# A change to a kernel

A Trainium2 kernel in Tile. Each change is traced through the code before it is run; then its result is given, and at the end why.

## The inputs

From the reference program:

~~~python
D_MODEL = 1024
BATCH = 1
SEQ = 1024
DEPTH = 1
DEC_BATCH = 1
DEC_SEQ = 32
PAST_LEN = 512
CHUNK = 64
Q_BLOCK = 128
H_A = 8
NOPE = 64
ROPE = 32
DV = 64
Q_RANK = 384
KV_RANK = 256
ROPE_BASE = 10000.0
H_B = 8
D_HB = 64
D_FF = 2816
CONV_W = 3
EPS = 1e-6
NEG = -1e30
MLA_SCALE = (NOPE + ROPE) ** -0.5
SB_SCALE = D_HB ** -0.5
IN_SPLITS = [int(v) for v in np.cumsum([Q_RANK, KV_RANK, ROPE, H_B * D_HB, H_B * D_HB, H_B * D_HB, D_MODEL])]
N_IN = Q_RANK + KV_RANK + ROPE + 3 * H_B * D_HB + 2 * D_MODEL
kernel_name = "mla_stickbreaking_gated_hybrid_streaming_step"
_drawn_inputs = setup_inputs
def setup_inputs(seed: int = 0) -> dict:
    key = jax.random.key(seed)
    ks = iter(jax.random.split(key, 40))
    nrm = lambda shape, s=1.0: jax.random.normal(next(ks), shape, jnp.float32) * s
    gain = lambda n: 1.0 + nrm((DEPTH, n), 0.05)
    L = DEPTH
    return {
        "x_prompt": nrm((BATCH, SEQ, D_MODEL)),
        "x_sample": nrm((DEC_BATCH, DEC_SEQ, D_MODEL)),
        "cache_mla_ckv": nrm((L, DEC_BATCH, PAST_LEN, KV_RANK)),
        "cache_mla_krope": nrm((L, DEC_BATCH, PAST_LEN, ROPE)),
        "cache_sb_k": nrm((L, DEC_BATCH, PAST_LEN, H_B, D_HB)),
        "cache_sb_v": nrm((L, DEC_BATCH, PAST_LEN, H_B, D_HB)),
        "state_ffn_conv": nrm((L, DEC_BATCH, CONV_W - 1, 2 * D_FF)),
        "c_prompt": nrm((BATCH, D_MODEL)),
        "c_sample": nrm((DEC_BATCH, D_MODEL)),
        "w_ada": nrm((L, D_MODEL, 6 * D_MODEL), D_MODEL ** -0.5),
        "b_ada": nrm((L, 6 * D_MODEL), 0.01),
        "g_pre_mix": gain(D_MODEL),
        "g_post_mix": gain(D_MODEL),
        "g_pre_ffn": gain(D_MODEL),
        "g_post_ffn": gain(D_MODEL),
        "w_in": nrm((L, D_MODEL, N_IN), D_MODEL ** -0.5),
        "g_q_lat": gain(Q_RANK),
        "w_uq": nrm((L, Q_RANK, H_A * (NOPE + ROPE)), Q_RANK ** -0.5),
        "g_kv_lat": gain(KV_RANK),
        "w_uk": nrm((L, KV_RANK, H_A * NOPE), KV_RANK ** -0.5),
        "w_uv": nrm((L, KV_RANK, H_A * DV), KV_RANK ** -0.5),
        "w_proj_a": nrm((L, H_A * DV, D_MODEL), (H_A * DV) ** -0.5),
        "w_proj_b": nrm((L, H_B * D_HB, D_MODEL), (H_B * D_HB) ** -0.5),
        "w_out": nrm((L, D_MODEL, D_MODEL), D_MODEL ** -0.5),
        "w_up": nrm((L, D_MODEL, 2 * D_FF), D_MODEL ** -0.5),
        "conv_w": nrm((L, CONV_W, 2 * D_FF), CONV_W ** -0.5),
        "conv_b": nrm((L, 2 * D_FF), 0.01),
        "w_down": nrm((L, D_FF, D_MODEL), D_FF ** -0.5),
    }
def setup_inputs(seed=0):
    import zlib
    import numpy as np
    out = dict(_drawn_inputs(seed))
    spreads = {}
    factors = {'cache_mla_krope': 2.693, 'b_ada': 3.413, 'g_q_lat': 8.0, 'conv_b': 8.0}
    for name, (base, spread) in spreads.items():
        noise = np.random.default_rng([zlib.crc32(name.encode()), seed]).standard_normal(out[name].shape)
        drawn = base * np.exp(spread * noise) if base else spread * noise
        out[name] = __import__('jax').numpy.asarray(drawn.astype(out[name].dtype))
    for name, factor in factors.items():
        out[name] = (out[name] * factor).astype(out[name].dtype)
    return out
~~~

## The kernel

This version passes the check below. Parts that the changes do not touch are left out, as marked.

~~~python
import numpy as np
from contextlib import ExitStack
import concourse.bass as bass
import concourse.tile as tile
from concourse import mybir
F32 = mybir.dt.float32
F32R = mybir.dt.float32r
BF16 = mybir.dt.bfloat16
AF = mybir.ActivationFunctionType
ALU = mybir.AluOpType
AX = mybir.AxisListType
PSUM = bass.MemoryType.PSUM
DRAM = bass.MemoryType.DRAM
P = 128
D = 1024
KT = 8
TP = 1024
TS = 32
T = TP + TS
NB = 352
PAST = 512
KS = PAST + TS
# ... lines 23 to 28 left out
BIG = 1056
class K:
    def __init__(self, tc, a, ctx):
        self.tc, self.nc, self.a, self.ctx = tc, tc.nc, a, ctx
        self.n = 0
# ... lines 34 to 40 stand in the diff
        return self.tl(self.ps, [P, 512], F32, tag)
    def hi(self, out, in_, scale=1.0):
        self.nc.scalar.activation(out, in_, AF.Identity, scale=scale)
    def lo(self, out, full, hi):
        self.nc.vector.tensor_tensor(out, full, hi.bitcast(F32), ALU.subtract)
    def mm3(self, ps, lh, ll, rh, rl, start, stop):
        m = self.nc.tensor.matmul
        m(ps, lh, rh, start=start, stop=False)
        m(ps, lh, rl, start=False, stop=False)
        m(ps, ll, rh, start=False, stop=stop)
    def wload(self, parts):
        nc = self.nc
        raw = self.tl(self.W, [P, 1024], F32, "wr")
        for c0, n, src, k in parts:
            nc.sync.dma_start(raw[:, c0 : c0 + n].rearrange("p (k c) -> p k c", k=k), src)
        return raw
    def wsplit(self, raw, n=1024):
        h = self.tl(self.W, [P, 1024], F32R, "wh")
        l = self.tl(self.W, [P, 1024], F32R, "wl")
        self.hi(h[:, :n], raw[:, :n])
        self.lo(l[:, :n], raw[:, :n], h[:, :n])
        return h, l
# ... lines 63 to 69 left out
    def sumsq(self, src, rows, pool, tag, width=1024):
# ... lines 71 to 74 left out
    def consts(self):
# ... lines 76 to 79 left out
        self.ps = self.ctx.enter_context(self.tc.tile_pool(name="ps", bufs=2, space=PSUM))
        self.dr = self.ctx.enter_context(self.tc.tile_pool(name="scratch", bufs=1, space=DRAM))
        self.W = self.ctx.enter_context(self.tc.tile_pool(name="w", bufs=2))
        def ct(shape, dt=F32, name="c"):
# ... lines 84 to 97 left out
        self.mq = ct([1, P], BF16)
        nc.vector.memset(self.mq[:, 0:64], 1.0)
        nc.vector.memset(self.mq[:, 64:128], 0.0)
        self.mk64 = ct([1, 64], BF16)
# ... lines 102 to 116 left out
        ps = self.bank("tr")
# ... lines 118 to 125 left out
        ps = self.bank("tr")
# ... lines 127 to 129 left out
    def ada_prep(self, tp):
# ... lines 131 to 134 left out
        sg = self.tl(tp, [16, P], F32, "sg")
        nc.scalar.activation(sg, cr, AF.Exp, scale=-1.0)
        nc.vector.tensor_scalar(sg, sg, 1.0, None, ALU.add)
        nc.vector.reciprocal(sg, sg)
        nc.vector.tensor_tensor(sg, sg, cr, ALU.mult)
        ps = self.bank("tr")
        nc.tensor.transpose(ps[:, :16], sg, self.idt[:16, :16])
        self.cT = self.cp.tile([P, 8, 32], F32, name="cT")
        nc.vector.memset(self.cT, 0.0)
        nc.vector.tensor_copy(self.cT[:, :, 0:2], ps[:, 0:16].rearrange("p (j k) -> p k j", j=2))
        self.gtd = self.dr.tile([2, 2, D], F32, name="gtd")
# ... lines 146 to 163 stand in the diff
            tr = self.bank("tr")
            for c in range(2):
                nc.tensor.transpose(tr[:, c * P : c * P + P], self.acc[:, c * P : c * P + P], self.idt)
            nc.vector.tensor_copy(
                self.adaT[:, v].rearrange("p (j c) e -> p c j e", j=4),
                tr[:, 0:256].rearrange("p (c j r) -> p c j r", c=2, j=4)[:, :, :, 0:2],
            )
            if v in (1, 4):
                self.gain(self.g1 if v == 1 else self.g2, v, 0 if v == 1 else 8)
            if v in (2, 5):
                for j in range(4):
                    nc.gpsimd.dma_start(self.gtd[v // 3, :, j * 256 : j * 256 + 256], self.acc[32 * j : 32 * j + 2])
        del self.ada_todo[:n]
# ... lines 177 to 217 left out
        ps = self.bank("tr")
# ... lines 219 to 222 left out
    def new_H(self):
        self.Hp = self.tc.alloc_tile_pool(name=self.nm("H"), bufs=1, side="right")
        self.Hh = [self.Hp.tile([P, T], F32R, name=self.nm("hh")) for _ in range(KT)]
        self.Hl = [self.Hp.tile([P, T], F32R, name=self.nm("hl")) for _ in range(KT)]
    def stage_h(self):
# ... lines 228 to 230 left out
        with self.tc.tile_pool(name="st_h", bufs=2) as tp, self.tc.tile_pool(name="wada", bufs=8) as wp:
# ... lines 232 to 249 left out
    def mtile(self, wh, wl, xh, xl, blocks, nk, tag="mm"):
        for c0, n in blocks:
# ... lines 252 to 256 left out
    BLK = ((0, NB), (NB, NB), (2 * NB, NB))
    def w_in_tile(self, c0):
        raw = self.wload([(0, 1024, self.a["w_in"][0, :, c0 : c0 + P].rearrange("(k p) c -> p k c", p=P), 8)])
        h, l = self.wsplit(raw)
        v = lambda t: t.rearrange("p (k c) -> p k c", k=8)
        return v(h), v(l)
    def to_natural(self, f, outs, ev):
        nc = self.nc
        for t0 in (0, 4, 8):
            tr = self.bank("tr")
            n = 4 if t0 < 8 else 1
            for j in range(n):
# ... lines 269 to 275 stand in the diff
        Qo = self.tl(self.Sp, [P, TP], F32R, "Q")
        wh, wl = self.w_in_tile(q0)
        for c0, n, ps in self.mtile(wh, wl, self.Hh, self.Hl, self.BLK, KT):
            m = min(n, TP - c0)
            c = slice(c0, c0 + m)
            self.hi(Qe[0:64, c], ps[0:64, :m], 0.125)
            self.hi(Qo[64:128, c], ps[64:128, :m], 0.125)
            st = nc.vector.scalar_tensor_tensor
            st(Qe[64:128, c], ps[0:64, :m], 0.125, Qe[0:64, c].bitcast(F32), ALU.mult, ALU.subtract)
            st(Qo[0:64, c], ps[64:128, :m], 0.125, Qo[64:128, c].bitcast(F32), ALU.mult, ALU.subtract)
            if m < n:
                nc.scalar.mul(self.qsb[:, p], ps[:, m:n], 0.125)
        KHe = self.tl(self.Sp, [P, TP], F32R, "KH")
        KHo = self.tl(self.Sp, [P, TP], F32R, "KH")
        KL = self.tl(self.Sp, [P, TP], F32R, "KL")
        kf = self.tl(self.At, [P, BIG], F32, "big")
        wh, wl = self.w_in_tile(k0)
        for c0, n, ps in self.mtile(wh, wl, self.Hh, self.Hl, self.BLK, KT):
            nc.scalar.copy(kf[:, c0 : c0 + n], ps[:, :n])
        s = slice(0, TP)
        nc.vector.tensor_copy(KHe[0:64, s], kf[0:64, s])
        nc.vector.tensor_copy(KHo[64:128, s], kf[64:128, s])
        self.lo(KL[0:64, s], kf[0:64, s], KHe[0:64, s])
        self.lo(KL[64:128, s], kf[64:128, s], KHo[64:128, s])
        self.hi(KHe[64:128, s], kf[0:64, s])
        self.hi(KHo[0:64, s], kf[64:128, s])
# ... lines 302 to 308 stand in the diff
                    dst = a[f"sb{name}_p"][0, 0, t0 * P : (t0 + n) * P, pc].rearrange("(j r) h d -> r j (h d)", r=P)
                else:
                    dst = a[f"sb{name}_s"][0, 0, :, pc].rearrange("r h d -> r (h d)").unsqueeze(1)
                nc.gpsimd.dma_start(dst, st[:r, : n * P].rearrange("r (j c) -> r j c", j=n))
                if after:
                    after(st, tr, t0, n, r)
            return ev
        self.to_natural(kf, None, ev_out("k"))
        V = self.tl(self.Sp, [P, 8, 2, P], F32R, "V")
        vf = self.tl(self.At, [P, BIG], F32, "big")
        wh, wl = self.w_in_tile(v0)
        for c0, n, ps in self.mtile(wh, wl, self.Hh, self.Hl, self.BLK, KT):
            nc.scalar.copy(vf[:, c0 : c0 + n], ps[:, :n])
        def vsplit(st, tr, t0, n, r):
            if t0 < 8:
                sv = st.rearrange("r (j h d) -> r j h d", j=4, h=2)
                nc.vector.tensor_copy(V[:, t0 : t0 + 4, :, 0:64], sv)
# ... lines 326 to 334 stand in the diff
            rows = slice(64 * h, 64 * h + 64)
            nc.tensor.matmul(ps[:, :n], Q[:, q], KH[:, c0 : c0 + n], start=True, stop=False)
            if last:
                d = i * P - c0
# ... lines 339 to 363 stand in the diff
        np_ = len(pieces)
        mx = self.tl(self.sm, [P, 2], F32, "mx")
        for i, (ps, c0, n) in enumerate(pieces):
            nc.vector.tensor_reduce(mx[:, i : i + 1], ps[:, :n], AX.X, ALU.max, negate=True)
# ... lines 368 to 373 left out
        for i, (ps, c0, n) in enumerate(pieces):
            nc.scalar.activation(B[:, c0 : c0 + n], ps[:, :n], AF.Exp, bias=m, accum_out=sm[:, i : i + 1])
        s = sm[:, 0:1]
        rc = self.tl(self.sm, [P, 1], F32, "rc")
        if np_ == 2:
            nc.vector.tensor_tensor(rc, sm[:, 0:1], sm[:, 1:2], ALU.add)
            s = rc
        ri = self.tl(self.sm, [P, 1], F32, "ri")
# ... lines 382 to 388 stand in the diff
            for i in (2 * u, 2 * u + 1):
                w = (i + 1) * P
                np_ = 1 if w <= 512 else 2
                n = w // np_
                pieces = []
                for j in range(np_):
                    ps = self.tl(self.ps, [P, 512], F32, "s")
                    score(h, ps, i, j * n, max(n, 256), j == np_ - 1)
                    pieces.append((ps, j * n, n))
                at.append(weights(pieces, w))
            pv = self.tl(self.ps, [P, 512], F32, "pv")
            for jb in range(0, 2 * u + 2, 2):
                diag = jb == 2 * u
                tr = self.bank("tr")
                c0 = P if diag else 0
                for s in range(2):
                    b = jb + 1 - s
                    for q in range(2):
                        if b <= 2 * u + q:
                            nc.tensor.transpose(tr[:, (2 * s + q) * P : (2 * s + q + 1) * P],
                                                at[q][:, b * P : b * P + P], self.idt)
                if diag:
                    ph, pl = self.PTd[self.ptd_i % len(self.PTd)]
                    self.ptd_i += 1
                else:
                    ph = self.tl(self.At, [P, 512], F32R, "PTh")
                    pl = self.tl(self.At, [P, 512], F32R, "PTl")
                self.hi(ph[:, c0:], tr[:, c0:])
                self.lo(pl[:, c0:], tr[:, c0:], ph[:, c0:])
# ... lines 418 to 429 stand in the diff
        tr = self.bank("tr")
        for j in range(4):
            nc.tensor.transpose(tr[:, j * P : j * P + P], B[:, j * P : j * P + P], self.idt)
        nc.scalar.copy(PT[:, 0:512], tr)
        tr = self.bank("tr")
        nc.tensor.transpose(tr[:TS, :P], B[:, 512:544], self.idt)
        nc.scalar.copy(PT[:TS, 512:640], tr[:TS, :P])
        return PT
    def pv_sample(self, PT, b, vals, os):
        nc = self.nc
        for pp in range(2):
            pv = self.tl(self.ps, [P, 512], F32, "pv")
            for kt in range(5):
                r = P if kt < 4 else TS
                nc.tensor.matmul(pv[:, :64], vals(kt, pp), PT[:r, kt * P + pp * 64 : kt * P + pp * 64 + 64],
                                 start=kt == 0, stop=kt == 4)
            for h in range(2):
                nc.vector.tensor_copy(os[64 * h : 64 * h + 64, 2 * b + pp, :],
# ... lines 448 to 455 stand in the diff
            nc.vector.tensor_copy(QZ[r, :, 32 * h : 32 * h + 32], self.qsb[r])
        for b in range(2):
            hs = slice(4 * b, 4 * b + 4)
            ck = self.tl(self.At, [P, TP], F32, "A")
# ... lines 460 to 465 stand in the diff
            for pp in range(2):
                tr = self.bank("tr")
                for t in range(4):
                    c = t * 256 + pp * P
                    nc.tensor.transpose(tr[:, t * P : t * P + P], ck[:, c : c + P], self.idt)
                nc.scalar.copy(KT_[pp][:, :PAST], tr)
                nc.vector.tensor_copy(KT_[pp][:, PAST:KS], self.ksb[:, 2 * b + pp])
            pieces = []
            for j in range(2):
                ps = self.tl(self.ps, [P, 512], F32, "s")
                for pp in range(2):
                    c = j * 272
                    r = slice(64 * pp, 64 * pp + 64)
                    nc.tensor.matmul(ps[r, :272], QZ[:, 2 * b + pp], KT_[pp][:, c : c + 272], start=True, stop=j == 0)
                    if j == 1:
                        nc.tensor.matmul(ps[r, :272], self.idb[:, r], self.msk[:, P : P + 272],
                                         start=False, stop=True)
                pieces.append((ps, j * 272, 272))
            B = self.sb_weights(pieces, KS)
            PT = self.ptrans_sample(B)
# ... lines 486 to 492 stand in the diff
        nc = self.nc
# ... lines 494 to 509 stand in the diff
            l = self.At.tile([P, 512], F32R, name=self.nm("ptd"), bufs=1)
            for x in (h, l):
# ... lines 512 to 545 stand in the diff
            nc.vector.tensor_tensor(u, r, r, ALU.mult)
            nc.vector.tensor_tensor(u, u, v, ALU.mult)
            nc.vector.tensor_scalar(u, u, -0.5, 1.5, ALU.mult, ALU.add)
            nc.vector.tensor_tensor(r, r, u, ALU.mult)
            for k, x in enumerate(f):
                y = x[:, c0 : c0 + w]
# ... lines 552 to 571 stand in the diff
                    nc.vector.tensor_copy(x[:, c0 : c0 + n_], ps[:, :n_])
            return f
# ... lines 574 to 580 stand in the diff
                    for k in range(2):
                        x = fc[k][:, (t + j) * P : (t + j) * P + r]
                        nc.tensor.transpose(tr[:r, j * 256 + k * P : j * 256 + k * P + P], x, self.idt)
                nc.scalar.copy(st[:r, : n * 256], tr[:r, : n * 256])
                if t < 8:
                    nc.gpsimd.dma_start(a["ckv_p"][0, 0, t * P : (t + 2) * P].rearrange("(j r) c -> r j c", r=P),
                                        st.rearrange("r (j c) -> r j c", j=2))
                else:
                    nc.gpsimd.dma_start(a["ckv_s"][0, 0], st[:r, :256])
            for k in range(2):
                self.hi(self.CPh[k], fc[k][:, :TP])
                self.lo(self.CPl[k], fc[k][:, :TP], self.CPh[k])
                nc.vector.tensor_copy(self.CN[:, k * TS : k * TS + TS], fc[k][:, TP:T])
# ... lines 594 to 596 left out
        raw = self.wload([(0, 256, a["w_in"][0, :, 640:672].rearrange("(k p) c -> p k c", p=P), 8)])
        h = self.tl(self.W, [P, 1024], F32R, "wh")
        l = self.tl(self.W, [P, 1024], F32R, "wl")
        rv = raw[:, 0:256].rearrange("p (k c) -> p k c", k=8)
        hv, lv = (x.rearrange("p (k c) -> p k c", k=8) for x in (h, l))
        for c in range(2):
# ... lines 603 to 625 stand in the diff
                            st[:, 0:256].rearrange("r (t c) -> r t c", t=8))
        nc.gpsimd.dma_start(a["krope_s"][0, 0], st[:TS, 256:288])
        fq = latent(0, 3)
        self.lat_norm(fq, 16, 384)
# ... lines 630 to 636 stand in the diff
                              a["cache_mla_krope"][0, 0].rearrange("(t p) c -> p t c", p=P))
# ... lines 638 to 676 stand in the diff
            ])
            h = self.tl(self.W, [P, 1024], F32R, "wh")
            l = self.tl(self.W, [P, 1024], F32R, "wl")
            rq = raw[:, 0:576].rearrange("p (k h c) -> p k h c", k=3, h=2)
            hq, lq = (x[:, 0:768].rearrange("p (k h c) -> p k h c", k=3, h=2) for x in (h, l))
            for d0, s0, n in ((0, 0, 96), (96, 80, 16), (112, 64, 16)):
                for e in range(2):
                    self.hi(hq[:, :, e, d0 : d0 + n], rq[:, :, e, s0 : s0 + n])
                    self.lo(lq[:, :, e, d0 : d0 + n], rq[:, :, e, s0 : s0 + n], hq[:, :, e, d0 : d0 + n])
# ... lines 686 to 727 stand in the diff
        KSm = M.tile([P, 4, KS], F32, name="KSm")
        VSm = [M.tile([P, 5, 256], F32, name=f"VSm{i}") for i in range(2)]
        CSh = self.CSh = [M.tile([P, KS], F32R, name=self.nm("CSh")) for _ in range(2)]
        CSl = self.CSl = [M.tile([P, KS], F32R, name=self.nm("CSl")) for _ in range(2)]
        cc = self.tl(self.At, [P, TP], F32, "A")
        nc.sync.dma_start(cc.rearrange("p (t c) -> p t c", t=4),
                          a["cache_mla_ckv"][0, 0].rearrange("(t p) c -> p t c", p=P))
        for k in range(2):
            tr = self.bank("tr")
            for t in range(4):
                nc.tensor.transpose(tr[:, t * P : t * P + P], cc[:, t * 256 + k * P : t * 256 + k * P + P], self.idt)
            self.hi(CSh[k][:, :PAST], tr)
# ... lines 740 to 743 left out
        raw = self.wload([(0, 1024, a["w_uk"][0].rearrange("(k p) c -> p k c", p=P), 2)])
        hk, lk = (x.rearrange("p (k c) -> p k c", k=2) for x in self.wsplit(raw))
        for p in range(4):
            pc = slice(p * P, p * P + P)
            for c0, n, ps in self.mtile(hk[:, :, pc], lk[:, :, pc], CSh, CSl, ((0, 272), (272, 272)), 2):
                nc.scalar.copy(KSm[:, p, c0 : c0 + n], ps[:, :n])
        raw = self.wload([(0, 1024, a["w_uv"][0].rearrange("(k p) c -> p k c", p=P), 2)])
        hv, lv = (x.rearrange("p (k c) -> p k c", k=2) for x in self.wsplit(raw))
        for t in range(5):
            r = P if t < 4 else TS
            tk = slice(t * P, t * P + r)
            ps = self.bank("mm")
            for k in range(2):
# ... lines 757 to 770 stand in the diff
                pieces.append((ps, j * 272, 272))
            PT = self.ptrans_sample(self.mla_weights(pieces, KS))
            def vals(kt, pp):
                r = P if kt < 4 else TS
                return VSm[b][:r, kt, pp * P : pp * P + P]
            self.pv_sample(PT, b, vals, os)
        nc.gpsimd.dma_start(self.oad[:, :, TP:T].rearrange("k p t -> p k t"), os)
        M.release()
    def natural(self, facc, lhs, ws, first, done=None):
        nc = self.nc
        n = 0
        for t in range(8):
            tk = slice(t * P, t * P + P)
# ... lines 784 to 795 left out
    def natural_s(self, facc, lhs, ws, first, done=None):
        nc = self.nc
        ps = self.bank("pv")
        mm = [(x, w) for x, wl in zip(lhs, ws) for w in wl]
# ... lines 800 to 831 left out
    def stage_merge(self):
# ... lines 833 to 835 left out
        E3 = self.tc.alloc_tile_pool(name="mrg3", bufs=2)
        O = self.tc.alloc_tile_pool(name="mrgo", bufs=1, side="right")
        OT = {}
        for nm, d in (("b", self.obd), ("a", self.oad)):
# ... lines 840 to 848 left out
        def nat(done=None):
# ... lines 850 to 857 left out
        for m in range(KT):
            mc = slice(m * P, (m + 1) * P)
            raw = self.wload([(0, 512, a["w_proj_a"][0, :, mc].rearrange("(k p) c -> p k c", p=P), 4),
# ... lines 861 to 883 left out
            raw = self.tl(self.W, [P, D], F32, "wr")
# ... lines 885 to 891 left out
        tmp = self.tl(E3, [P, T], F32, "t")[:, :D]
# ... lines 893 to 918 left out
    def stage_ffn(self):
# ... lines 920 to 922 left out
        F = self.tc.alloc_tile_pool(name="ffn", bufs=2)
        UW = 1060
        YW = 1058
        pend = []
        def up(ch):
            ys = []
            for s in range(2):
                cc = s * NCH + ch
                raw = self.wload([(0, 1024, a["w_up"][0, :, cc * P : cc * P + P].rearrange("(k p) c -> p k c", p=P),
# ... lines 932 to 953 left out
            gh = self.tl(F, [P, TP], F32R, "gh")
            gl = self.tl(F, [P, TP], F32R, "gl")
# ... lines 956 to 959 left out
            raw = self.tl(F, [P, D], F32, "dr")
# ... lines 961 to 973 left out
        tr = self.bank("tr")
        st = self.tl(F, [P, UW], F32, "ue")[:44, :512]
# ... lines 976 to 982 left out
        tmp = self.tl(self.W, [P, D], F32, "wr")
        Gs, tmps, xs = (self.tl(F, [P, 256], F32, g) for g in ("Gs", "tmps", "xs"))
        self.gate_rows(1, "g_post_ffn", G, Gs, tmp, tmps)
        def done(t):
# ... lines 987 to 992 left out
            x = self.tl(F, [P, UW], F32, "ue")[:, :D]
            nc.sync.dma_start(x, self.x1d[t])
            self.post(f, self.rstd(self.sumsq(f, P, F, "y", YW), D, P), G, x)
            nc.gpsimd.dma_start(a["y_p"][0, t * P : t * P + P], f)
        down(N - 1, done)
        F.release()
        F1.release()
        self.Hp.release()
# ... lines 1001 to 1010 stand in the diff
    with ExitStack() as ctx:
        K(tc, a, ctx).run()
_INS = ["x_prompt", "x_sample", "cache_mla_ckv", "cache_mla_krope", "cache_sb_k", "cache_sb_v", "state_ffn_conv",
        "c_prompt", "c_sample", "w_ada", "b_ada", "g_pre_mix", "g_post_mix", "g_pre_ffn", "g_post_ffn", "w_in",
        "g_q_lat", "w_uq", "g_kv_lat", "w_uk", "w_uv", "w_proj_a", "w_proj_b", "w_out", "w_up", "conv_w", "conv_b",
        "w_down"]
_OUTS = [("y_p", (1, TP, D)), ("y_s", (1, TS, D)),
         ("ckv_p", (1, 1, TP, 256)), ("krope_p", (1, 1, TP, 32)), ("sbk_p", (1, 1, TP, 8, 64)),
         ("sbv_p", (1, 1, TP, 8, 64)), ("conv_p", (1, 1, 2, 2 * FF)),
         ("ckv_s", (1, 1, TS, 256)), ("krope_s", (1, 1, TS, 32)), ("sbk_s", (1, 1, TS, 8, 64)),
         ("sbv_s", (1, 1, TS, 8, 64)), ("conv_s", (1, 1, 2, 2 * FF))]
# ... lines 1022 to 1047 left out
    for i, (n, shape) in enumerate(_OUTS):
# ... lines 1049 to 1053 left out
~~~

## The check

Each version is built for the chip and then run in the instruction-level simulator with its race detector on. The run must end, and the outputs must be finite and agree with the reference within bounds. A version can fail by a data race, a semaphore race, a deadlock, NaN or inf, wrong values, a read of memory that it has not written, or a refusal by the build. The simulator fills memory that was never written with NaN and refuses most reads of bytes that still belong to an earlier tile. Tile gives a tile its slot at its first write; tiles of one tag take their slots in the order in which the code first writes them, while other ready work may be reordered; a deadlock over slots is found when the kernel is built.

## Change 1, to the kernel above

~~~diff
--- before.py
+++ after.py
@@ -34,7 +34,7 @@
     def nm(self, s):
         self.n += 1
         return f"{s}_{self.n}"
-    BUFS = {"A": 6, "Q": 3, "big": 3, "t": 6, "gh": 3, "gl": 3, "ada": 1}
+    BUFS = {"A": 5, "QX": 3, "nl": 5, "t": 6, "gh": 3, "gl": 3, "ada": 1}
     def tl(self, pool, shape, dt=F32, tag=None):
         return pool.tile(shape, dt, tag=tag, name=self.nm(tag or "t"), bufs=self.BUFS.get(tag))
     def bank(self, tag):
@@ -146,18 +146,20 @@
         self.ada_todo = [(v, k) for v in range(6) for k in range(KT)]
     def ada_step(self, n, pool, tp):
         nc, a = self.nc, self.a
-        for v, k in self.ada_todo[:n]:
-            if k == 0:
-                self.acc = self.tl(tp, [P, 256], F32, "ada")
+        for i in range(0, n, 2):
+            ps = self.bank("mm")
+            for v, k in self.ada_todo[i : i + 2]:
+                if k == 0:
+                    self.acc = self.tl(tp, [P, 256], F32, "ada")
+                    for j in range(4):
+                        c = v * D + j * 256
+                        nc.sync.dma_start(self.acc[32 * j : 32 * j + 32],
+                                          a["b_ada"][0, c : c + 256].partition_broadcast(32))
+                w = self.tl(pool, [P, D], F32, "wr")
+                nc.sync.dma_start(w, a["w_ada"][0, k * P : (k + 1) * P, v * D : (v + 1) * D])
                 for j in range(4):
-                    c = v * D + j * 256
-                    nc.sync.dma_start(self.acc[32 * j : 32 * j + 32], a["b_ada"][0, c : c + 256].partition_broadcast(32))
-            w = self.tl(pool, [P, D], F32, "wr")
-            nc.sync.dma_start(w, a["w_ada"][0, k * P : (k + 1) * P, v * D : (v + 1) * D])
-            ps = self.bank("mm")
-            for j in range(4):
-                nc.tensor.matmul(ps[32 * j : 32 * j + 32, :256], self.cT[:, k], w[:, j * 256 : j * 256 + 256],
-                                 start=True, stop=True)
+                    nc.tensor.matmul(ps[32 * j : 32 * j + 32, :256], self.cT[:, k], w[:, j * 256 : j * 256 + 256],
+                                     start=k % 2 == 0, stop=k % 2 == 1)
             nc.vector.tensor_tensor(self.acc, self.acc, ps[:, :256], ALU.add)
             if k < KT - 1:
                 continue
@@ -269,7 +271,7 @@
                 r = P if t0 < 8 else TS
                 nc.tensor.transpose(tr[:r, j * P : j * P + P], f[:, (t0 + j) * P : (t0 + j) * P + r], self.idt)
             ev(tr, t0, n, P if t0 < 8 else TS)
-    def sb_pair(self, p):
+    def sb_project(self, p):
         nc, a = self.nc, self.a
         q0, k0, v0 = 672 + p * P, 672 + 512 + p * P, 672 + 1024 + p * P
         Qe = self.tl(self.Sp, [P, TP], F32R, "Q")
@@ -302,7 +304,7 @@
         nc.gpsimd.tensor_copy(self.ksb[:, p], kf[:, TP:T])
         def ev_out(name, after=None):
             def ev(tr, t0, n, r):
-                st = self.tl(self.Sp, [P, 512], F32, "nat")
+                st = self.tl(self.X, [P, 512], F32, "nat")
                 nc.scalar.copy(st[:r, : n * P], tr[:r, : n * P])
                 pc = slice(2 * p, 2 * p + 2)
                 if t0 < 8:
@@ -326,9 +328,11 @@
                 nc.vector.tensor_tensor(V[:, t0 : t0 + 4, :, 64:128], sv,
                                         V[:, t0 : t0 + 4, :, 0:64].bitcast(F32), ALU.subtract)
             else:
-                nc.gpsimd.tensor_copy(self.vsb[:, p * P : p * P + P], st[:r, :P])
+                nc.gpsimd.dma_start(self.vsbd[:, p * P : p * P + P], st[:r, :P])
         self.to_natural(vf, None, ev_out("v", vsplit))
-        o = self.tl(self.At, [P, BIG], F32, "big")
+        return Qe, Qo, KHe, KHo, KL, V
+    def sb_attend(self, p, Qe, Qo, KHe, KHo, KL, V):
+        nc = self.nc
         def score(h, ps, i, c0, n, last):
             q = slice(i * P, (i + 1) * P)
             Q, KH = (Qe, KHe) if h == 0 else (Qo, KHo)
@@ -339,25 +343,23 @@
                 nc.tensor.matmul(ps[:, d : d + P], self.idb, self.msk[:, 0:P], start=False, stop=False)
             nc.tensor.matmul(ps[:, :n], Q[rows, q], KL[rows, c0 : c0 + n], start=False, stop=True)
         for h in range(2):
-            self.attend(h, score, self.sb_weights, V, o)
-        nc.gpsimd.dma_start(self.obd[p, :, 0:TP], o[:, 0:TP])
+            self.attend(h, score, self.sb_weights, lambda b: V[:, b, h], self.obd[p])
     def sb_weights(self, pieces, w):
         nc = self.nc
         A = self.tl(self.At, [P, TP], F32, "A")
-        B = self.tl(self.At, [P, TP], F32, "A")
         for ps, c0, n in pieces:
             c = slice(c0, c0 + n)
             nc.scalar.activation(A[:, c], ps[:, :n], AF.Abs)
             nc.scalar.activation(A[:, c], A[:, c], AF.Exp, scale=-1.0)
             nc.scalar.activation(A[:, c], A[:, c], AF.Ln, bias=1.0)
             nc.vector.scalar_tensor_tensor(A[:, c], ps[:, :n], 0.0, A[:, c], ALU.max, ALU.add)
-        nc.vector.tensor_tensor_scan(B[:, w - 1 :: -1] if w == TP else B[:, :w][:, ::-1], A[:, :w][:, ::-1],
-                                     A[:, :w][:, ::-1], 0.0, ALU.add, ALU.bypass)
+        r = A[:, :w][:, ::-1]
+        nc.vector.tensor_tensor_scan(r, r, r, 0.0, ALU.add, ALU.bypass)
         for ps, c0, n in pieces:
             c = slice(c0, c0 + n)
-            nc.vector.tensor_tensor(B[:, c], ps[:, :n], B[:, c], ALU.subtract)
-        nc.scalar.activation(B[:, :w], B[:, :w], AF.Exp)
-        return B
+            nc.vector.tensor_tensor(A[:, c], ps[:, :n], A[:, c], ALU.subtract)
+        nc.scalar.activation(A[:, :w], A[:, :w], AF.Exp)
+        return A
     def mla_weights(self, pieces, w):
         nc = self.nc
         B = self.tl(self.At, [P, TP], F32, "A")
@@ -382,7 +384,7 @@
         nc.vector.reciprocal(ri, s)
         nc.vector.tensor_scalar(B[:, :w], B[:, :w], ri, None, ALU.mult)
         return B
-    def attend(self, h, score, weights, V, o):
+    def attend(self, h, score, weights, vals, od):
         nc = self.nc
         for u in range(4):
             at = []
@@ -418,12 +420,14 @@
                 for s in range(2):
                     b = jb + 1 - s
                     for j, x in enumerate((ph, pl)):
-                        nc.tensor.matmul(pv[:, :256], V[:, b, h], x[:, s * 256 : s * 256 + 256],
+                        nc.tensor.matmul(pv[:, :256], vals(b), x[:, s * 256 : s * 256 + 256],
                                          start=(jb == 0 and s == 0 and j == 0), stop=(diag and s == 1 and j == 1))
-            tmp = self.tl(self.sm2, [P, 256], F32, "otmp")
+            tmp = self.tl(self.At, [P, 256], F32, "otmp")
+            o = self.tl(self.At, [P, 256], F32, "o")
             r, q = slice(64 * h, 64 * h + 64), slice(64 - 64 * h, 128 - 64 * h)
             nc.scalar.copy(tmp[r], pv[q, :256])
-            nc.vector.tensor_tensor(o[r, u * 256 : u * 256 + 256], pv[r, :256], tmp[r], ALU.add)
+            nc.vector.tensor_tensor(o[r], pv[r, :256], tmp[r], ALU.add)
+            nc.gpsimd.dma_start(od[r, u * 256 : u * 256 + 256], o[r])
     def ptrans_sample(self, B):
         nc = self.nc
         PT = self.tl(self.At, [P, TP], F32, "A")
@@ -448,8 +452,8 @@
                                       pv[64 * h : 64 * h + 64, 32 * h : 32 * h + 32])
     def sb_sample(self):
         nc, a = self.nc, self.a
-        os = self.sm2.tile([P, 4, TS], F32, name=self.nm("os"), tag="os", bufs=1)
-        QZ = self.sm2.tile([P, 4, 64], F32, name=self.nm("QZ"), tag="QZ", bufs=1)
+        os = self.At.tile([P, 4, TS], F32, name=self.nm("os"), tag="os", bufs=1)
+        QZ = self.At.tile([P, 4, 64], F32, name=self.nm("QZ"), tag="QZ", bufs=1)
         nc.vector.memset(QZ, 0.0)
         for h in range(2):
             r = slice(64 * h, 64 * h + 64)
@@ -460,6 +464,8 @@
             nc.sync.dma_start(ck.rearrange("p (t c) -> p t c", t=4),
                               a["cache_sb_k"][0, 0, :, hs].rearrange("(t p) h d -> p t (h d)", p=P))
             cv = self.tl(self.At, [P, BIG], F32, "big")
+            vn = self.tl(self.X, [P, 512], F32, "nat")
+            nc.sync.dma_start(vn[:TS, :256], self.vsbd[:, b * 256 : b * 256 + 256])
             nc.sync.dma_start(cv[:, :TP].rearrange("p (t c) -> p t c", t=4),
                               a["cache_sb_v"][0, 0, :, hs].rearrange("(t p) h d -> p t (h d)", p=P))
             KT_ = [self.tl(self.At, [P, TP], F32, "A") for _ in range(2)]
@@ -486,7 +492,7 @@
             def vals(kt, pp):
                 if kt < 4:
                     return cv[:, kt * 256 + pp * P : kt * 256 + pp * P + P]
-                return self.vsb[:, (2 * b + pp) * P : (2 * b + pp + 1) * P]
+                return vn[:TS, pp * P : pp * P + P]
             self.pv_sample(PT, b, vals, os)
         nc.gpsimd.dma_start(self.obd[:, :, TP:T].rearrange("k p t -> p k t"), os)
     def gates(self, ms):
@@ -494,16 +500,16 @@
         for m in ms:
             wh, wl = self.w_in_tile(2208 + m * P)
             if self.ada_todo:
-                self.ada_step(2, self.W, self.At)
+                self.ada_step(2, self.W, self.X)
             for c0, n, ps in self.mtile(wh, wl, self.Hh, self.Hl, self.BLK, KT):
-                g = self.tl(self.At, [P, 512], F32, "nat")
+                g = self.tl(self.X, [P, 512], F32, "nat")
                 nc.vector.tensor_copy(g[:, :n], ps[:, :n])
                 nc.gpsimd.dma_start(self.gd[m, :, c0 : c0 + n], g[:, :n])
     def att_pools(self):
         nc = self.nc
-        self.sm2 = self.At = self.tc.alloc_tile_pool(name="att", bufs=2)
+        self.At = self.tc.alloc_tile_pool(name="att", bufs=2)
         self.PTd = []
-        z = self.tl(self.sm2, [P, 256], F32, "otmp")[:, :P]
+        z = self.tl(self.At, [P, 256], F32, "otmp")[:, :P]
         nc.vector.memset(z, 0.0)
         for i in range(1):
             h = self.At.tile([P, 512], F32R, name=self.nm("ptd"), bufs=1)
@@ -512,34 +518,45 @@
                 nc.vector.tensor_copy(x[:, 0:P], z)
             self.PTd.append((h, l))
         self.ptd_i = 0
-        self.obd = self.dr.tile([4, P, T], F32, name="obd")
-        self.oad = self.dr.tile([4, P, T], F32, name="oad")
-        self.gd = self.dr.tile([16, P, T], F32, name="gd")
-        self.x1d = self.dr.tile([8, P, D], F32, name="x1d")
-        self.x1s = self.dr.tile([P, 256], F32, name="x1s")
-    def stage_sb(self):
-        S = self.Sp = self.tc.alloc_tile_pool(name="sb", bufs=2)
-        self.qsb = S.tile([P, 4, TS], F32, name="qsb", bufs=1)
-        self.ksb = S.tile([P, 4, TS], F32, name="ksb", bufs=1)
-        self.vsb = S.tile([TS, 512], F32, name="vsb", bufs=1)
+    def scratch(self):
+        d = lambda n, shape, dt=F32: self.dr.tile(shape, dt, name=n)
+        self.obd = d("obd", [4, P, T])
+        self.oad = d("oad", [4, P, T])
+        self.gd = d("gd", [16, P, T])
+        self.x1d = d("x1d", [8, P, D])
+        self.x1s = d("x1s", [P, 256])
+        self.vsbd = d("vsbd", [TS, 512])
+        self.qd = d("qd", [8, 2, P, TP], F32R)
+        self.kd = d("kd", [4, 2, P, TP], F32R)
+        self.vd = d("vd", [8, P, 8, P], F32R)
+    def stage_attention(self):
+        self.att_pools()
+        S = self.Sp = self.tc.alloc_tile_pool(name="sb", bufs=1)
+        self.qsb = self.Y.tile([P, 4, TS], F32, name="qsb")
+        self.ksb = self.Y.tile([P, 4, TS], F32, name="ksb")
         for p in range(4):
-            self.sb_pair(p)
-            self.gates(range(4 * p, 4 * p + 4))
+            t = self.sb_project(p)
+            self.sb_attend(p, *t)
+            for h in range(2):
+                self.mla_attend(2 * p + h)
+            self.gates(range(4 + 3 * p, 7 + 3 * p))
+        self.Sp.release()
         self.sb_sample()
-        self.Sp.release()
+        self.mla_sample(self.QZm, self.QRm)
+        self.At.release()
+        self.Hp.release()
+        self.X.release()
+        self.Y.release()
     def lat_norm(self, f, g0, n):
         nc = self.nc
-        sl = lambda: self.tl(self.At, [P, 512], F32, "nat")[:, :NB]
+        sl = lambda: self.tl(self.Lp, [P, NB], F32, "nl")
         for c0, w in self.BLK:
             ps = self.bank("mm")
-            sq = self.tl(self.At, [P, TP], F32, "A")
-            sq2 = self.tl(self.At, [P, TP], F32, "A")
             for k, x in enumerate(f):
-                d = sq if k < 2 else sq2
-                d = d[:, (k % 2) * 512 : (k % 2) * 512 + w]
+                d = sl()
                 nc.scalar.activation(d, x[:, c0 : c0 + w], AF.Square)
                 nc.tensor.matmul(ps[:, :w], self.ones, d, start=k == 0, stop=k == len(f) - 1)
-            v, r, u = sq[:, :w], sq[:, 512 : 512 + w], sl()
+            v, r, u = sl(), sl(), sl()
             nc.scalar.activation(v, ps[:, :w], AF.Identity, bias=self.epsc, scale=1.0 / n)
             nc.scalar.activation(r, v, AF.Ln)
             nc.scalar.activation(r, r, AF.Exp, scale=-0.5)
@@ -552,20 +569,24 @@
                 nc.vector.scalar_tensor_tensor(y, y, self.gvT[:, g0 + k : g0 + k + 1], r, ALU.mult, ALU.mult)
     def stage_lat(self):
         nc, a = self.nc, self.a
-        L = self.Lp = self.tc.alloc_tile_pool(name="lat", bufs=1)
-        t1 = lambda w, dt=F32R: L.tile([P, w], dt, name=self.nm("lat"))
+        Y = self.Y = self.tc.alloc_tile_pool(name="y", bufs=1)
+        X = self.X = self.tc.alloc_tile_pool(name="x", bufs=2)
+        L = self.Lp = self.tc.alloc_tile_pool(name="lat", bufs=2)
+        t1 = lambda w, dt=F32R: L.tile([P, w], dt, name=self.nm("lat"), bufs=1)
         self.QLh = [t1(T) for _ in range(3)]
         self.QLl = [t1(T) for _ in range(3)]
         self.CPh = [t1(TP) for _ in range(2)]
         self.CPl = [t1(TP) for _ in range(2)]
-        self.CN = t1(2 * TS, F32)
-        self.KR = t1(TP + KS, F32)
-        self.QZm = L.tile([P, 4, 64], F32, name="QZm")
-        self.QRm = L.tile([P, 8, TS], F32, name="QRm")
+        self.KH = Y.tile([P, TP], F32R, name="KHm")
+        self.KLo = Y.tile([P, TP], F32R, name="KLm")
+        self.CN = Y.tile([P, 2 * TS], F32, name="CN")
+        self.KRs = Y.tile([P, KS], F32, name="KRs")
+        self.QZm = Y.tile([P, 4, 64], F32, name="QZm")
+        self.QRm = Y.tile([P, 8, TS], F32, name="QRm")
         def latent(m0, n):
             f = []
             for m in range(m0, m0 + n):
-                x = self.tl(self.At, [P, T], F32, "big")
+                x = self.tl(L, [P, T], F32, "f")
                 f.append(x)
                 wh, wl = self.w_in_tile(m * P)
                 for c0, n_, ps in self.mtile(wh, wl, self.Hh, self.Hl, self.BLK, KT):
@@ -574,7 +595,7 @@
         def ckv_out():
             for t in range(0, 9, 2):
                 tr = self.bank("tr")
-                st = self.tl(self.At, [P, 512], F32, "nat")
+                st = self.tl(X, [P, 512], F32, "nat")
                 r = P if t < 8 else TS
                 n = 2 if t < 8 else 1
                 for j in range(n):
@@ -603,23 +624,22 @@
             for d0, s0, n in ((32 * c, 0, 32), (64 + 32 * c, 16, 16), (80 + 32 * c, 0, 16)):
                 self.hi(hv[:, :, d0 : d0 + n], rv[:, :, s0 : s0 + n])
                 self.lo(lv[:, :, d0 : d0 + n], rv[:, :, s0 : s0 + n], hv[:, :, d0 : d0 + n])
-        KR = self.KR
+        KR = self.tl(L, [P, T], F32, "f")
         for c0, n, ps in self.mtile(hv, lv, self.Hh, self.Hl, self.BLK, KT):
-            tab = self.tl(self.At, [P, TP], F32, "A")
-            ta, tb = tab[:, :512], tab[:, 512:]
-            ct = self.tl(self.At, [P, 512], F32, "nat")
+            ta, tb = (self.tl(L, [P, NB], F32, "nl") for _ in range(2))
+            ct = self.tl(X, [P, 512], F32, "nat")
             nc.sync.dma_start(ct[:, :n], a["k_ropek"][:, c0 : c0 + n])
             nc.vector.tensor_tensor(ta[64:128, :n], ps[0:64, :n], ct[0:64, :n], ALU.mult)
             nc.vector.tensor_tensor(tb[64:128, :n], ps[64:128, :n], ct[64:128, :n], ALU.mult)
-            w = min(n, TP - c0)
-            nc.vector.tensor_tensor(KR[64:128, c0 : c0 + w], ta[64:128, :w], tb[64:128, :w], ALU.add)
-            if w < n:
-                nc.vector.tensor_tensor(KR[64:128, TP + PAST :], ta[64:128, w:n], tb[64:128, w:n], ALU.add)
+            nc.vector.tensor_tensor(KR[64:128, c0 : c0 + n], ta[64:128, :n], tb[64:128, :n], ALU.add)
+        self.hi(self.KH[64:128], KR[64:128, :TP])
+        self.lo(self.KLo[64:128], KR[64:128, :TP], self.KH[64:128])
+        nc.vector.tensor_copy(self.KRs[64:128, PAST:KS], KR[64:128, TP:T])
         tr = self.bank("tr")
         for t in range(9):
-            c, r = (t * P, P) if t < 8 else (TP + PAST, TS)
+            c, r = t * P, P if t < 8 else TS
             nc.tensor.transpose(tr[:r, t * 32 : t * 32 + 32], KR[64:96, c : c + r], self.idt[64:96, 64:96])
-        st = self.tl(self.At, [P, 512], F32, "nat")
+        st = self.tl(X, [P, 512], F32, "nat")
         nc.scalar.copy(st[:, 0:256], tr[:, 0:256])
         nc.scalar.copy(st[:TS, 256:288], tr[:TS, 256:288])
         nc.gpsimd.dma_start(a["krope_p"][0, 0].rearrange("(t r) c -> r t c", r=P),
@@ -630,7 +650,7 @@
         for k in range(3):
             self.hi(self.QLh[k], fq[k])
             self.lo(self.QLl[k], fq[k], self.QLh[k])
-        kr = self.tl(self.At, [P, 512], F32, "nat")
+        kr = self.tl(X, [P, 512], F32, "nat")
         nc.vector.memset(kr, 0.0)
         for c in range(2):
             nc.sync.dma_start(kr.rearrange("p (t c) -> p t c", t=4)[:, :, 64 + 32 * c : 96 + 32 * c],
@@ -638,39 +658,34 @@
         tr = self.bank("tr")
         for t in range(4):
             nc.tensor.transpose(tr[:, t * P : t * P + P], kr[:, t * P : t * P + P], self.idt)
-        nc.scalar.copy(self.KR[64:128, TP : TP + PAST], tr[64:128])
-        self.Hp.release()
-    def stage_mla(self):
-        nc, a = self.nc, self.a
-        M = self.tc.alloc_tile_pool(name="mla", bufs=2, side="right")
+        nc.scalar.copy(self.KRs[64:128, :PAST], tr[64:128])
+        self.mla_project()
+        self.gates(range(4))
+        L.release()
+    def mla_project(self):
+        nc, a, M = self.nc, self.a, self.Lp
         qt = M.tile([P, T], F32, name="qt", bufs=1)
         nc.sync.dma_start(qt, a["k_ropeq"])
         QZ, QR = self.QZm, self.QRm
         nc.vector.memset(QZ, 0.0)
-        self.KH = [M.tile([P, TP], F32R, name=self.nm("KH"), bufs=1) for _ in range(2)]
-        self.KLo = [M.tile([P, TP], F32R, name=self.nm("KL"), bufs=1) for _ in range(2)]
-        for i in range(2):
-            self.hi(self.KH[i][64:128], self.KR[64:128, :TP])
-            self.lo(self.KLo[i][64:128], self.KR[64:128, :TP], self.KH[i][64:128])
-        Vs = None
+        for hf in range(2):
+            raw = self.wload([(0, 512, a["w_uv"][0, :, hf * 256 : hf * 256 + 256]
+                               .rearrange("(k p) c -> p k c", p=P), 2)])
+            h, l = self.wsplit(raw, 512)
+            for t in range(0, 8, 2):
+                ps = self.bank("mm")
+                V = self.tl(M, [P, 2, 4, P], F32R, "V")
+                for j in range(2):
+                    tk = slice((t + j) * P, (t + j + 1) * P)
+                    for k in range(2):
+                        self.mm3(ps[:, j * 256 : j * 256 + 256], self.CPh[k][:, tk], self.CPl[k][:, tk],
+                                 h[:, k * 256 : k * 256 + 256], l[:, k * 256 : k * 256 + 256], k == 0, k == 1)
+                pv = ps.rearrange("r (j h d) -> r j h d", j=2, h=4)
+                self.hi(V[:, :, :, 0:64], pv)
+                self.lo(V[:, :, :, 64:128], pv, V[:, :, :, 0:64])
+                for e in range(4):
+                    nc.gpsimd.dma_start(self.vd[4 * hf + e, :, t : t + 2], V[:, :, e])
         for p in range(4):
-            if p % 2 == 0:
-                hf = p // 2
-                raw = self.wload([(0, 512, a["w_uv"][0, :, hf * 256 : hf * 256 + 256]
-                                   .rearrange("(k p) c -> p k c", p=P), 2)])
-                h, l = self.wsplit(raw, 512)
-                Vs = [self.tl(M, [P, 8, 2, P], F32R, "V") for _ in range(2)]
-                for t in range(0, 8, 2):
-                    ps = self.bank("mm")
-                    for j in range(2):
-                        tk = slice((t + j) * P, (t + j + 1) * P)
-                        for k in range(2):
-                            self.mm3(ps[:, j * 256 : j * 256 + 256], self.CPh[k][:, tk], self.CPl[k][:, tk],
-                                     h[:, k * 256 : k * 256 + 256], l[:, k * 256 : k * 256 + 256], k == 0, k == 1)
-                    pv = ps.rearrange("r (j q h d) -> r j q h d", j=2, q=2, h=2)
-                    for q in range(2):
-                        self.hi(Vs[q][:, t : t + 2, :, 0:64], pv[:, :, q])
-                        self.lo(Vs[q][:, t : t + 2, :, 64:128], pv[:, :, q], Vs[q][:, t : t + 2, :, 0:64])
             raw = self.wload([
                 (0, 576, a["w_uq"][0, :, p * 192 : p * 192 + 192].rearrange("(k p) c -> p k c", p=P), 3),
                 (576, 256, a["w_uk"][0, :, p * P : p * P + P].rearrange("(k p) c -> p k c", p=P), 2),
@@ -686,42 +701,48 @@
             self.hi(h[:, 768:1024], raw[:, 576:832])
             self.lo(l[:, 768:1024], raw[:, 576:832], h[:, 768:1024])
             hk, lk = (x[:, 768:1024].rearrange("p (k c) -> p k c", k=2) for x in (h, l))
-            QH, QL = [], []
             for e in range(2):
-                qh = self.tl(M, [P, TP], F32R, "QH")
-                ql = self.tl(M, [P, TP], F32R, "QL")
-                qf = self.tl(self.At, [P, BIG], F32, "big")
+                qh = self.tl(M, [P, TP], F32R, "QX")
+                ql = self.tl(M, [P, TP], F32R, "QX")
+                qf = self.tl(M, [P, T], F32, "f")
                 for c0, n, ps in self.mtile(hq[:, :, e], lq[:, :, e], self.QLh, self.QLl, self.BLK, 3):
                     nc.vector.tensor_tensor(qf[:, c0 : c0 + n], ps[:, :n], qt[:, c0 : c0 + n], ALU.mult)
                 self.hi(qh, qf[:, :TP])
                 self.lo(ql, qf[:, :TP], qh)
                 nc.vector.tensor_copy(QZ[64 * e : 64 * e + 64, p, 32 * e : 32 * e + 32], qf[0:64, TP:T])
                 nc.vector.tensor_copy(QR[64:128, 2 * p + e], qf[64:128, TP:T])
-                QH.append(qh)
-                QL.append(ql)
+                nc.gpsimd.dma_start(self.qd[2 * p + e, 0], qh)
+                nc.gpsimd.dma_start(self.qd[2 * p + e, 1], ql)
+            kh = self.tl(M, [P, TP], F32R, "QX")
+            kl = self.tl(M, [P, TP], F32R, "QX")
             for c0, n, ps in self.mtile(hk, lk, self.CPh, self.CPl, ((0, 512), (512, 512)), 2):
                 c = slice(c0, c0 + n)
-                for e in range(2):
-                    r = slice(64 * e, 64 * e + 64)
-                    self.hi(self.KH[e][0:64, c], ps[r, :n])
-                    self.lo(self.KLo[e][0:64, c], ps[r, :n], self.KH[e][0:64, c])
-            o = self.tl(self.At, [P, BIG], F32, "big")
-            def score(e, ps, i, c0, n, last):
-                q, c = slice(i * P, (i + 1) * P), slice(c0, c0 + n)
-                m = nc.tensor.matmul
-                m(ps[:, :n], QH[e][:, q], self.KH[e][:, c], start=True, stop=False)
-                m(ps[:, :n], QH[e][:, q], self.KLo[e][:, c], start=False, stop=False)
-                if last:
-                    d = i * P - c0 + 64
-                    m(ps[:, d : d + 64], self.mq, self.mk64, start=False, stop=False)
-                m(ps[:, :n], QL[e][:, q], self.KH[e][:, c], start=False, stop=True)
-            for e in range(2):
-                self.attend(e, score, self.mla_weights, Vs[p % 2], o)
-            nc.gpsimd.dma_start(self.oad[p, :, 0:TP], o[:, 0:TP])
-        M.release()
-        self.mla_sample(QZ, QR)
-        self.Lp.release()
-        self.At.release()
+                self.hi(kh[:, c], ps[:, :n])
+                self.lo(kl[:, c], ps[:, :n], kh[:, c])
+            nc.gpsimd.dma_start(self.kd[p, 0], kh)
+            nc.gpsimd.dma_start(self.kd[p, 1], kl)
+    def mla_attend(self, hd):
+        nc = self.nc
+        p, e = hd // 2, hd % 2
+        qh = self.tl(self.Sp, [P, TP], F32R, "QHm")
+        ql = self.tl(self.Sp, [P, TP], F32R, "QLm")
+        V = self.tl(self.Sp, [P, 8, P], F32R, "Vm")
+        rows = slice(64 * e, 64 * e + 64)
+        nc.gpsimd.dma_start(qh, self.qd[hd, 0])
+        nc.gpsimd.dma_start(self.KH[0:64], self.kd[p, 0, rows])
+        nc.gpsimd.dma_start(self.KLo[0:64], self.kd[p, 1, rows])
+        nc.gpsimd.dma_start(ql, self.qd[hd, 1])
+        nc.gpsimd.dma_start(V, self.vd[hd])
+        def score(_, ps, i, c0, n, last):
+            q, c = slice(i * P, (i + 1) * P), slice(c0, c0 + n)
+            m = nc.tensor.matmul
+            m(ps[:, :n], qh[:, q], self.KH[:, c], start=True, stop=False)
+            m(ps[:, :n], qh[:, q], self.KLo[:, c], start=False, stop=False)
+            if last:
+                d = i * P - c0 + 64
+                m(ps[:, d : d + 64], self.mq, self.mk64, start=False, stop=False)
+            m(ps[:, :n], ql[:, q], self.KH[:, c], start=False, stop=True)
+        self.attend(e, score, self.mla_weights, lambda b: V[:, b], self.oad[p])
     def mla_sample(self, QZ, QR):
         nc, a = self.nc, self.a
         M = self.tc.alloc_tile_pool(name="mlas", bufs=1, side="right")
@@ -757,14 +778,14 @@
                 self.mm3(ps[:r], CSh[k][:, tk], CSl[k][:, tk], hv[:, k], lv[:, k], k == 0, k == 1)
             for hf in range(2):
                 nc.scalar.copy(VSm[hf][:r, t], ps[:r, hf * 256 : hf * 256 + 256])
-        os = self.sm2.tile([P, 4, TS], F32, name=self.nm("os"), tag="os", bufs=1)
+        os = self.At.tile([P, 4, TS], F32, name=self.nm("os"), tag="os", bufs=1)
         for b in range(2):
             pieces = []
             for j in range(2):
                 c = slice(j * 272, j * 272 + 272)
                 ps = self.tl(self.ps, [P, 512], F32, "s")
                 nc.tensor.matmul(ps[:, :272], QR[64:128, 4 * b : 4 * b + 4].rearrange("p h q -> p (h q)"),
-                                 self.KR[64:128, TP + j * 272 : TP + j * 272 + 272], start=True, stop=False, skip_group_check=True)
+                                 self.KRs[64:128, c], start=True, stop=False, skip_group_check=True)
                 for pp in range(2):
                     nc.tensor.matmul(ps[64 * pp : 64 * pp + 64, :272], QZ[:, 2 * b + pp], KSm[:, 2 * b + pp, c],
                                      start=False, stop=True, skip_group_check=True)
@@ -1001,10 +1022,9 @@
     def run(self, upto=99):
         self.consts()
         self.stage_h()
-        self.att_pools()
-        self.stage_sb()
+        self.scratch()
         self.stage_lat()
-        self.stage_mla()
+        self.stage_attention()
         self.stage_merge()
         self.stage_ffn()
 def body(tc, a):
~~~

### Trace

1. The diff, hunk by hunk.
   - `BUFS`: `"A"` goes from 6 to 5. `"Q": 3` and `"big": 3` leave; `"QX": 3` and `"nl": 5` enter.
   - `ada_step`: two k-steps accumulate in one "mm" bank, then one add into `acc`.
   - `sb_pair` splits into `sb_project` and `sb_attend`. "nat" moves to pool X, and `vsb` becomes DRAM `vsbd`.
   - `sb_weights` scans in place in A.
   - `attend` takes `vals` and `od`, with a new "o" tile in At.
   - `sb_sample` loads `vn` from `vsbd`. `gates` uses X.
   - `scratch` adds `qd`, `kd`, `vd` in DRAM. `stage_attention` opens `Sp` with `bufs=1`.
   - `lat_norm` uses tag "nl". `stage_lat` opens Y, X and L (`bufs=2`), and latent tiles take tag "f".
   - `mla_project` spills q, k, v; `mla_attend` reloads them. `mla_sample` reads `KRs`. `run` is reordered.

2. `ada_step`. With n=2 in `gates`, i=0 and the slice is `ada_todo[0:2]`, an even k and then the odd one. Could the `start` flags of the four j strips clear one another? Each strip writes `ps[32 * j : 32 * j + 32]`, its own quadrant. The Trainium skill's PSUM page says the clear covers the bank on written quadrants only, so k even starts and k odd adds in the same quadrant. After the inner loop k is odd; k=7 goes on to the transposes. The gates calls are 4 + 4·3 = 16, so 32 steps are consumed, as with the old sixteen calls. The n used in `stage_h` is in left-out lines. This closes for `gates`.

3. In-place scan: `r = A[:, :w][:, ::-1]` is input and output, so each element is written where it was read, in the same order. With addition and bypass, in1 has no effect. The following subtract reads `A[:, c]` and writes the same columns. No shift between input and output exists, so no later input is overwritten.

4. `attend` output. For h=0, r is rows 0:64 and q is 64:128: `tmp[r]` copies the other half of `pv`, and `o[r]` adds the two. For h=1 the halves swap and the sum is the same. The store reads only `o[r]`, which the add wrote. For u=0 the columns are 0:256, for u=3 they are 768:1024. Closed.

5. Spill indices. `V[:, :, e]` is [P,2,P] and goes to `vd[4*hf+e, :, t:t+2]`, also [P,2,P]; the head is 4·hf+e, read back as `vd[hd]`. `kd[p, 0, rows]` gives the 64 rows of head e into `KH[0:64]`; rows 64:128 come from `self.hi(self.KH[64:128], KR[64:128, :TP])`. All these DMAs issue from GpSimd, the engine the Trainium skill's DMA page requires for a float32r destination, which counts as a cast. Every loaded byte has a writer.

6. `vsbd`: `sb_project` writes columns p·128 for p=0..3; `vn[:TS, :256]` reads b·256. `vals(4, pp)` reads `vn[:TS, pp*P ...]`. Written before read, and rows match TS=32.

7. Pool lifetimes: Y, X, L, then L is released; At and Sp open; Sp, At, Hp, X, Y release in order. `mlas` sits on the right side above Hp and is released inside `mla_sample`. `qsb` and `ksb` are in Y, so releasing Sp before `sb_sample` harms nothing.

8. Slots of tag "f" in L. `BUFS.get("f")` is None, so the pool default of 2 applies. How many "f" tiles must be alive together? The ckv call with two chunks fits. `KR` takes one. Then `fq = latent(0, 3)` runs: m=0 writes f0, m=1 writes f1, m=2 calls `self.tl(L, [P, T], F32, "f")` for a third. `f.append(x)` keeps all three, and `self.lat_norm(fq, 16, 384)` follows.

9. Can f0 be released before f2's first write? In `lat_norm`, each block's sum runs `for k, x in enumerate(f)`: k=0,1,2 with `stop=k == len(f) - 1`. The final multiply into `y` of f0 needs `r`, which comes from `ps` after the k=2 matmul, whose input is the square of f2. So f0's last use depends on f2, f2's first write needs a slot from f0 or f1, and f1 has the same dependence. KR held a slot before, but its readers finish alone. The wait is a cycle on every schedule. In the old code "big" had 3 slots.

10. A second place of the same kind: `Sp` now has `bufs=1`, and "Q" is no longer in `BUFS`. `sb_project` takes Qe and Qo both under "Q", one slot. In the first block `self.hi(Qe[0:64, c], ...)` claims it; `self.hi(Qo[64:128, c], ...)` needs it too. Qe is used until `sb_attend`, which follows. Could Qe finish first by reordering? Each block's "mm" bank is also read by the Qo writes, so two of the three blocks hold both banks, and Qe's third block is never written. For u=3 the scores need columns 768:1024, which lie in that block. Qe never ends. KHe and KHo share the one "KH" slot likewise; the old pool gave 2.

11. Space in `stage_lat`: L is 25344 + 16384 + 8448 + 7040 + 4224 + 12288 + 8192 = 81920 bytes. With H 67584, W 24576, Y 13696 and X 5120 that is 192896 of about 208 KiB per partition. The constants are left out in part; the printed ones are small, so no refusal for space is shown.

12. Ranking. Steps 2 to 7 close. Step 9 is a slot cycle certain on every schedule and met in `stage_lat`; step 10 is a second, in `sb_project`. Slots are assigned while the kernel is built, so the forecast is that the build finds a deadlock before any value is computed.

Verdict before the run: it deadlocks (chance of passing: 3 in 100).

### Result

The version deadlocked.

~~~text
DeadlockException: Deadlock detected!
Tile ada_751_3923 (needed by I-3924, InstDMACopy from kernel.py::156) is waiting for a slot of tag 'ada' of pool 'x' (bufs=1); all of that tag's slots are held by ada_366_2019.
Tile wh_276_1428 (needed by I-1430, InstActivation from kernel.py::43) is waiting for a slot of tag 'wh' of pool 'w' (bufs=2); all of that tag's slots are held by wh_236_1170, wh_265_1342.
Tile wr_305_1637 (needed by I-1638, InstDMACopy from kernel.py::55) is waiting for a slot of tag 'wr' of pool 'w' (bufs=2); all of that tag's slots are held by wr_275_1426, wr_286_1512.
Tile f_234_1167 (needed by I-1199, InstTensorCopy from kernel.py::593) is waiting for a slot of tag 'f' of pool 'lat' (bufs=2); all of that tag's slots are held by f_220_997, f_227_1082.
Tile mm_240_1226 (needed by I-1227, InstMatmult from kernel.py::48) is waiting for a slot of tag 'mm' of pool 'ps' (bufs=2); all of that tag's slots are held by mm_238_1174, mm_239_1200.
If the tiles on a line above must be live at the same time, raise bufs= for their tag or give some of them another tag.
  line 1070, in kernel: with tile.TileContext(nc) as tc:
~~~

## Trying a fix

Step 9 found it: f_234_1167 is the third fq tile, and f_220_997 with f_227_1082 fill both slots until lat_norm. Its copies keep mm_238_1174 and mm_239_1200. Three slots are needed there; step 10's "Q" and "KH" need two each in Sp.

~~~diff
--- before.py
+++ after.py
@@ -35,5 +35,5 @@
         self.n += 1
         return f"{s}_{self.n}"
-    BUFS = {"A": 5, "QX": 3, "nl": 5, "t": 6, "gh": 3, "gl": 3, "ada": 1}
+    BUFS = {"A": 5, "lf": 3, "Q": 2, "KH": 2, "QX": 3, "nl": 5, "t": 6, "gh": 3, "gl": 3, "ada": 1}
     def tl(self, pool, shape, dt=F32, tag=None):
         return pool.tile(shape, dt, tag=tag, name=self.nm(tag or "t"), bufs=self.BUFS.get(tag))
@@ -587,5 +587,5 @@
             f = []
             for m in range(m0, m0 + n):
-                x = self.tl(L, [P, T], F32, "f")
+                x = self.tl(L, [P, T], F32, "lf")
                 f.append(x)
                 wh, wl = self.w_in_tile(m * P)
@@ -625,5 +625,5 @@
                 self.hi(hv[:, :, d0 : d0 + n], rv[:, :, s0 : s0 + n])
                 self.lo(lv[:, :, d0 : d0 + n], rv[:, :, s0 : s0 + n], hv[:, :, d0 : d0 + n])
-        KR = self.tl(L, [P, T], F32, "f")
+        KR = self.tl(L, [P, T], F32, "lf")
         for c0, n, ps in self.mtile(hv, lv, self.Hh, self.Hl, self.BLK, KT):
             ta, tb = (self.tl(L, [P, NB], F32, "nl") for _ in range(2))
@@ -705,5 +705,5 @@
                 qh = self.tl(M, [P, TP], F32R, "QX")
                 ql = self.tl(M, [P, TP], F32R, "QX")
-                qf = self.tl(M, [P, T], F32, "f")
+                qf = self.tl(M, [P, T], F32, "lf")
                 for c0, n, ps in self.mtile(hq[:, :, e], lq[:, :, e], self.QLh, self.QLl, self.BLK, 3):
                     nc.vector.tensor_tensor(qf[:, c0 : c0 + n], ps[:, :n], qt[:, c0 : c0 + n], ALU.mult)
~~~

Three "lf" slots hold fq together; two "Q" and two "KH" slots hold each pair. The latent stage grows by 4224 bytes to 197120, and the attention stage comes to about 198784 with Sp at 40960; the old attention pools took about 202624 beside the same constants, so space should hold. The rename leaves hidden tags alone. What remains is a fault the deadlock hid, such as in the paired accumulation of ada_step. Chance of passing: 82 in 100.

The patched version passed the check.

The pass confirms that the patched version builds and agrees with the reference; it was not run on a chip. The patch cures the fault and keeps the whole change, at 4224 bytes more in `lat` and 8192 in `Sp`. No run tested the "Q" and "KH" entries alone. That "Q" and "KH" need two slots each, as said before the diff, is shown for "Q" only: scores of h=0 read KHe and never KHo.

## Why change 1 failed

Tiles that stay alive until one joint use need as many slots as there are tiles, since Tile gives each its slot at its first write; the message gives the same rule as its advice. Before the change the latent tiles had the tag "big", whose `"big": 3` covered the three of `fq = latent(0, 3)`.

On a chip. The build stops while the instructions are being ordered, so no program exists and nothing reaches a chip.

The trace in hindsight. The forecast of the trace was right. Steps 8 and 9 decided it: three tiles on a default of 2, and a sum over all of them before either slot frees. Step 10 named a second cycle, in `Sp`; the message does not show it, and no run tested it alone. It is argued for "Q" alone: "likewise" for "KH" is unsupported, since step 10 does not show that KHe must outlive KHo's first write. The patched version gives both tags two slots, so it meets neither question. Step 11's 192896 bytes recount correctly. Step 2's `stage_h` count rests on left-out lines, as does where step 8's ckv call stands, and neither bears on the finding.

To carry over. When a change moves tiles to a new tag or a pool with another `bufs`, count how many tiles of that tag must be live at the same time, as when a sum over all of them has to end before any is free, and compare with the slots that tag now gets.
